# A change to a kernel

A Trainium2 kernel in Tile. Each change is traced through the code before it is run; then its result is given, and at the end why.

## The inputs

From the reference program:

~~~python
D_MODEL = 1024
BATCH = 1
SEQ = 256
DEPTH = 2
ATT_HEADS = 8
ATT_HEAD_DIM = 64
ATT_WIDTH = ATT_HEADS * ATT_HEAD_DIM
IDX_HEADS = 4
IDX_DIM = 64
TOPK_MAX = 256
Q_BLOCK = 128
M_HEADS = 4
M_HEAD_DIM = 128
M_WIDTH = M_HEADS * M_HEAD_DIM
CHUNK = 128
CONV_K = 4
D_FF = 2816
ROPE_THETA = 10000.0
EPS = 1e-6
IN_SIZES = (ATT_WIDTH, ATT_HEAD_DIM, ATT_HEAD_DIM, IDX_HEADS * IDX_DIM, IDX_DIM, IDX_HEADS, 2 * M_WIDTH, M_WIDTH, M_WIDTH, M_HEADS, M_HEADS)
IN_COLS = ATT_WIDTH + 2 * ATT_HEAD_DIM + IDX_HEADS * IDX_DIM + IDX_DIM + IDX_HEADS + 4 * M_WIDTH + 2 * M_HEADS
HEAD_DIM = 64
BLOCK_Q = 128
NEG_INF = -1e30
NORM_EPS = 1e-6
DA_HEADS = 4
DA_QK = DA_HEADS * 2 * HEAD_DIM
DA_V = DA_HEADS * 2 * HEAD_DIM
GRID_W = 64
NA_HEADS = 4
NA_WIDTH = NA_HEADS * HEAD_DIM
NA_WIN_ROWS = 8
NA_WIN_COLS = 16
DIL_CONFIGS = ((128, 1), (512, 4), (2048, 16))
DIL_GROUPS = 3
DIL_HEADS = 4
DIL_WIDTH = DIL_GROUPS * DIL_HEADS * HEAD_DIM
DIL_OUT = DIL_HEADS * HEAD_DIM
def setup_inputs(seed=0):
    out = dict(first_inputs(seed))
    for name, value in second_inputs(seed + 1).items():
        if name != "x":
            out[name + "_2"] = value
    return out
def setup_inputs(seed=0):
    import zlib
    import numpy as np
    out = dict(_drawn_inputs(seed))
    spreads = {}
    factors = {'conv_b': 3.434,
     'q_norm': 4.907,
     'k_norm': 5.29,
     'm_norm': 2.984,
     'ffn2_norm': 2.941,
     'mix_norm_g_2': 8.0,
     'ffn_norm_g_2': 4.126,
     'da_lambda_2': 5.318,
     'da_subln_g_2': 8.0,
     'na_rpb_2': 8.0,
     'router_group_b_2': 8.0,
     'router_expert_b_2': 6.783,
     'final_norm_g_2': 2.836}
    for name, (base, spread) in spreads.items():
        noise = np.random.default_rng([zlib.crc32(name.encode()), seed]).standard_normal(out[name].shape)
        drawn = base * np.exp(spread * noise) if base else spread * noise
        out[name] = jnp.asarray(drawn.astype(out[name].dtype))
    for name, factor in factors.items():
        out[name] = (out[name] * factor).astype(out[name].dtype)
    return out
~~~

## The kernel

This version passes the check below. Parts that the changes do not touch are left out, as marked.

~~~python
import math
from contextlib import ExitStack
import numpy as np
import concourse.bass as bass
import concourse.tile as tile
from concourse import mybir
F32 = mybir.dt.float32
F32R = mybir.dt.float32r
BF16 = mybir.dt.bfloat16
AF = mybir.ActivationFunctionType
ALU = mybir.AluOpType
S = 256
D = 1024
KT = 8
DFF = 2816
EPS = 1e-6
RING = 5
SPL = 4
BIG = 7
LA = 2
ADA_STEPS = KT + 4
CO = {}
CW = [0, 0, 0]
for _n, _w, _i in (("ident", 128, 0), ("cos2", 128, 1), ("sin2", 128, 1), ("cmask", 256, 1), ("cm_kq", 128, 1),
# ... lines 25 to 27 left out
    CW[_i] += _w
def token_order():
    return np.arange(S).reshape(S // 4, 4).T.reshape(-1)
def constants():
    out = [np.zeros((128, w), np.float32) for w in CW]
    def put(n, a):
        i, o, w = CO[n]
        out[i][:a.shape[0], o:o + w] = a
# ... lines 36 to 53 left out
    cos, sin = np.tile(np.cos(ang[order]).T, (4, 1)), np.tile(np.sin(ang[order]).T, (4, 1))
# ... lines 55 to 65 left out
    put("iota", np.tile(np.arange(64, dtype=np.float32), (128, 2)))
    put("sel4", np.repeat(np.eye(4, dtype=np.float32), 128, axis=1))
    return out
def ap(t, off, dims):
    return bass.AP(tensor=t.tensor, offset=t.offset + off, ap=[list(d) for d in dims])
class Ctx:
    pass
def setup(es, tc, aps):
# ... lines 74 to 77 left out
    c.const = es.enter_context(tc.tile_pool(name="const", bufs=1))
    c.ring = es.enter_context(tc.tile_pool(name="ring", bufs=RING))
    c.spl = es.enter_context(tc.tile_pool(name="spl", bufs=SPL))
    c.xh = c.const.tile([128, KT, S], F32R, name="xh")
    c.xl = c.const.tile([128, KT, S], F32R, name="xl")
    ps = es.enter_context(tc.tile_pool(name="ps", bufs=1, space=bass.MemoryType.PSUM, reuse_waits="tile"))
    c.bank = lambda tag="wk": ps.tile([128, 512], F32, name=tag, bufs=4 if tag == "acc" else 2)
    turn = iter(())
    def either():
        nonlocal turn
        t = next(turn, None)
        if t is None:
            turn = iter(("ax",))
            t = "wk"
        return c.bank(t)
    c.either = either
    load_consts(c, 0, c.const)
    c.ones = c.const.tile([128, 1], F32, name="ones")
    nc.vector.memset(c.ones, 1.0)
    c.nhalf = c.const.tile([128, 32], F32, name="nhalf")
    nc.gpsimd.memset(c.nhalf, -0.5)
    return c
def load_consts(c, i, pool):
    t = pool.tile([128, CW[i]], F32, name=f"cst{i}")
# ... lines 102 to 105 left out
    elif i == 1:
# ... lines 107 to 111 left out
        c.zero4 = pool.tile([4, 128], F32, name="zero4")
        c.nc.gpsimd.memset(c.zero4, 0.0)
    else:
        c.cosf = cv("cosf")
        c.sinf = cv("sinf").rearrange("p (a s) -> p a s", a=2)
        c.dmask = cv("dmask").rearrange("p (t s) -> p t s", t=2)
        c.below16 = pool.tile([128, 128], BF16, name="below16")
        c.nc.vector.tensor_copy(c.below16, cv("below"))
        c.ones16 = pool.tile([128, 1], BF16, name="ones16")
        c.nc.vector.memset(c.ones16, 1.0)
        c.iota = cv("iota")
def mm(c, out, lhsT, rhs, start, stop):
    c.nc.tensor.matmul(out, lhsT, rhs, start=start, stop=stop, skip_group_check=True)
class WStream:
    def __init__(self, c, items):
        self.c, self.items = c, items
        self.ready, self.loaded, self.pos = [], [], 0
        self.then, self.end = None, len(items)
        self.more, self.turn, self.ahead = None, 0, LA
    def load(self, n=1):
        c = self.c
        while n and self.pos < self.end:
            srcs, a, b, step = self.items[self.pos]
            self.pos += 1
            n -= 1
            raw = c.ring.tile([128, 2048], F32, name="raw")
            for src, r0, r1, c0, c1 in srcs:
                c.nc.sync.dma_start(raw[:, :a * b].rearrange("p (a b) -> p a b", a=a)[:, r0:r1, c0:c1], src)
            self.loaded.append((raw, a, b, step))
            if self.then:
                self.then()
    def fill(self, n):
        nc = self.c.nc
        while len([r for r in self.ready if type(r) is tuple]) < n and (self.loaded or self.pos < self.end):
            if not self.loaded:
                self.load()
            raw, a, b, step = self.loaded.pop(0)
            if not step:
                self.ready.append(raw)
                continue
            for r in range(0, a, step):
                o, e = r * b, step * b
                self.turn ^= 1
                pool = self.more if self.more and self.turn else self.c.spl
                pair = pool.tile([128, 2048], F32R, name="pair")
                hi, lo = pair[:, 0:1024], pair[:, 1024:2048]
                nc.scalar.copy(hi[:, :e], raw[:, o:o + e])
                nc.vector.tensor_sub(lo[:, :e], raw[:, o:o + e], hi[:, :e])
                self.ready.append((hi, lo))
    def deeper(self, pool, ahead):
        self.more, self.ahead = pool, ahead
    def get(self):
        self.fill(self.ahead + 1)
        return self.ready.pop(next(i for i, r in enumerate(self.ready) if type(r) is tuple))
    def get_raw(self):
        n = self.ahead + 1
        while all(type(r) is tuple for r in self.ready):
            self.fill(n)
            n += 1
        return self.ready.pop(next(i for i, r in enumerate(self.ready) if type(r) is not tuple))
class Side:
    def __init__(self):
        self.tasks = []
    def add(self, g):
        self.tasks.append(g)
        return g
    def tick(self, n=1):
        for _ in range(n):
            for g in list(self.tasks):
                try:
                    next(g)
                except StopIteration:
                    self.tasks.remove(g)
    def drain(self, g=None):
        while self.tasks if g is None else g in self.tasks:
            self.tick()
def pipe(units, width=2):
    units, active, free = list(units), [], True
# ... lines 190 to 202 left out
def sum_squares(c, eng, ssum, sqs):
    nc = c.nc
    for b in range(4):
        sq = ssum if b == 0 else sqs[b % len(sqs)]
        nc.scalar.square(sq, c.x[:, 2 * b:2 * b + 2])
        if b:
            eng.tensor_add(ssum, ssum, sq)
        yield
class Scaled:
    def __init__(self, c, g):
        self.c, self.g, self.wait = c, g, []
    def done(self, k):
        c = self.c
        c.nc.scalar.activation(c.xh[:, k], c.x[:, k], AF.Copy, scale=self.g[:, k:k + 1])
        self.wait.append(k)
        self.low(2)
    def low(self, left):
        c = self.c
        while len(self.wait) > left:
            k = self.wait.pop(0)
            c.nc.vector.scalar_tensor_tensor(c.xl[:, k], c.x[:, k], self.g[:, k:k + 1], c.xh[:, k], op0=ALU.mult, op1=ALU.subtract)
    def pe(self):
        pass
    def end(self):
        self.low(0)
def norm_steps(c, pool, ssum):
# ... lines 229 to 233 left out
    rc = pool.tile([128, 2], F32, name="rc", bufs=1)
# ... lines 235 to 240 left out
    r = pool.tile([128, S], F32, name="rstd", bufs=1)
    nc.scalar.copy(r, p[:, :S])
    yield rc, r
def ffn_items(wg, wu, wd, extra=()):
    np_ = DFF // 256
    gu = lambda w, p: ([(w[:, p * 256:(p + 1) * 256].rearrange("(k p) c -> p k c", p=128), 0, 8, 0, 256)], 8, 256, 4)
    dn = lambda p: ([(wd[p * 256:(p + 1) * 256, :].rearrange("(k p) c -> p k c", p=128), 0, 2, 0, 1024)], 2, 1024, 1)
    out = []
    for p in range(np_):
        out += [gu(wg, p)] + ([dn(p - 2)] if p > 1 else []) + [gu(wu, p)]
    out += [dn(np_ - 2), dn(np_ - 1)]
    when = ada_ticks()
    for r in reversed(range(len(extra))):
        out.insert(when[(r // 4) * ADA_STEPS + 2 * (r % 4)] // 2 + 1, extra[r])
    return out
def ada_ticks():
    a, b, n = 11, 6 * (DFF // 256) - 4, 3 * ADA_STEPS
    return [a + (b - a) * i // n for i in range(n)]
def ffn(c, ws, pre, extra, xo=None):
    nc, tc = c.nc, c.tc
    NP = DFF // 256
    with ExitStack() as es:
        pool = es.enter_context(tc.tile_pool(name="ffn", bufs=2, reuse_waits="tile"))
        c.ada_tmp = (pool.tile([128, 1024], F32, name="adapart", bufs=1), pool.tile([64, 512], F32, name="adarow", bufs=1))
        ssum = pool.tile([128, 2, S], F32, name="ssum", bufs=1)
        squares = sum_squares(c, nc.gpsimd, ssum, [pool.tile([128, 2, S], F32, name="sq") for _ in range(2)])
        hs = {}
        count, when = 0, ada_ticks()
        def tick():
            nonlocal count
            next(squares, None)
            if count == 2:
                next(squares, None)
            for _ in range(when.count(count)):
                next(extra, None)
            count += 1
# ... lines 277 to 294 left out
        def gate(p):
            gt = pool.tile([128, 512], F32, name="gt")
            nc.vector.tensor_mul(v(gt), v(g_.pop(p)), rstd[:, None, :].to_broadcast([128, 2, S]))
            nc.scalar.activation(gt, gt, AF.Silu)
            return gt
        def up(p, gt):
            ut = pool.tile([128, 512], F32, name="ut", bufs=1)
            nc.vector.tensor_mul(v(ut), v(u_.pop(p)), rstd[:, None, :].to_broadcast([128, 2, S]))
            nc.vector.tensor_mul(ut, ut, gt)
            hh = pool.tile([128, 512], F32R, name="hh", bufs=3)
            hl = pool.tile([128, 512], F32R, name="hl", bufs=3)
            nc.scalar.copy(hh, ut)
            nc.vector.tensor_sub(hl, ut, hh)
            hs[p] = (hh, hl)
        def down(p):
            hh, hl = hs.pop(p)
            for f in range(2):
                hi, lo = ws.get()
                sl = slice(f * 256, f * 256 + 256)
                for m in range(8):
                    o = acc[m // 2][:, (m % 2) * 256:(m % 2) * 256 + 256]
                    w = slice(m * 128, m * 128 + 128)
                    mm(c, o, hi[:, w], hh[:, sl], p == 0 and f == 0 and m % 2 == 0, False)
                    mm(c, o, hi[:, w], hl[:, sl], False, False)
                    mm(c, o, lo[:, w], hh[:, sl], False, False)
                tick()
        def last():
            hh, hl = hs.pop(NP - 1)
            w2 = [ws.get() for _ in range(2)]
# ... lines 324 to 347 left out
        one = pool.tile([128, 1], F32, name="one", bufs=1)
        nc.scalar.activation(one, c.ones, AF.Silu)
        rstd = next(norm)[1]
# ... lines 351 to 362 left out
NEG = -3.0e38
GONE = -3.4028e38
FAR = -1.0e30
# ... lines 366 to 370 left out
    rows = lambda h: slice(h * 512, h * 512 + 512)
    rr = lambda s: s.rearrange("(k p) c -> p k c", p=128)
    def tok(c0):
        return [([(rr(w[rows(h), c0:c0 + 512]), 0, 4, 0, 512)], 4, 512, 2) for h in range(2)]
# ... lines 375 to 416 left out
def pe_t(c, out, in_):
    n = in_.shape[0]
    c.nc.tensor.transpose(out, in_, c.ident[:n, :n])
def swapped(t, dims_before, off=0):
    return bass.AP(tensor=t.tensor, offset=t.offset + off + 32,
                   ap=[list(t.ap[0])] + [list(d) for d in dims_before] + [[-32, 2], [1, 32]])
def mixer1(c, ws, pre, par):
# ... lines 424 to 427 left out
    with tc.tile_pool(name="mix1", bufs=1, reuse_waits="tile") as pool:
        T = lambda shape, name, bufs=1, dt=F32: pool.tile(shape, dt, name=name, bufs=bufs)
        def T4(shape, rest=None):
            t = pool.tile([128, 1024], F32, name="s4", bufs=3)
            n = int(np.prod(shape))
            return t[:, :n]
        P = lambda n: par[:, P1[n][0]:P1[n][0] + P1[n][1]]
# ... lines 435 to 444 left out
        rc, rstd = next(norm)
# ... lines 446 to 453 left out
        def index():
# ... lines 455 to 492 left out
            for t in range(2):
                n = 128 * (t + 1)
                R = T4((4, 256)).rearrange("p (h s) -> p h s", h=4)
# ... lines 496 to 522 left out
        def mgates(res):
            gi = T([128, 2, 8], "gi")
            nc.vector.tensor_add(gi, tb[:, :, 452:460], P("gate_b")[:, None, :].to_broadcast([128, 2, 8]))
            G = T([128, 10, S], "s10")[0:4]
# ... lines 527 to 595 left out
        hs = T([128, 2, 4], "hs")
# ... lines 597 to 624 left out
        def heads(j):
# ... lines 626 to 653 left out
            PT = []
# ... lines 655 to 669 left out
        def attention():
            yield from queries()
            while idx in side.tasks:
                yield
            yield from pipe(heads(j) for j in range(4))
        at = side.add(attention())
# ... lines 676 to 705 left out
        SC = 0.25 * 128 ** -0.5
        sT = []
        Z = T([128, 10, S], "s10").rearrange("p a s -> p (a s)")
        z4 = lambda i: Z[:, i * 512:i * 512 + 512].rearrange("p (h l) -> p h l", h=4)
        C = Z[:, 1536:1536 + 520].rearrange("p (h d) -> p h d", h=4)
# ... lines 711 to 823 left out
def ada_items(w, u):
    return [([(w[k * 256:k * 256 + 256, u * 1024:u * 1024 + 1024].rearrange("(k p) c -> p k c", p=128), 0, 2, 0, 1024)], 2, 1024, 0)
            for k in range(4)]
def silu_c(c, pool, cc):
    nc = c.nc
    cs = pool.tile([128, 8], F32, name="cs", bufs=1)
    nc.scalar.activation(cs, cc, AF.Tanh, scale=0.5)
    nc.vector.scalar_tensor_tensor(cs, cs, 1.0, cc, op0=ALU.add, op1=ALU.mult)
    nc.vector.tensor_scalar(cs, cs, 0.5, None, op0=ALU.mult)
    return cs
def ada(c, ws, cs, part, row, u, par, mod):
    nc = c.nc
    P = lambda n: par[:, P2[n][0]:P2[n][0] + P2[n][1]]
# ... lines 837 to 861 left out
    def halves(base):
        for a in range(2):
            for m in range(4):
                o.extend(range(base + m * 64 + a * 32, base + m * 64 + a * 32 + 32))
# ... lines 866 to 882 left out
def mixer2_items(w, pa_, pn, pd, wout):
# ... lines 884 to 888 left out
    G = 4608
    def proj(mp):
        cs = slice(mp * 256, mp * 256 + 256)
        return ([(rr(pa_[:, cs]), 0, 4, 0, 256), (rr(pn[:, cs]), 4, 6, 0, 256), (rr(pd[:, cs]), 6, 8, 0, 256)], 8, 256, 4)
# ... lines 893 to 900 left out
            out.append(dn(mp - 1))
    return out + [dn(3)]
class Sums:
    def __init__(self, c, pool, extra=None):
        self.c, self.extra = c, extra
        self.ss = pool.tile([128, 2, 3], F32, name="ss", bufs=1)
        self.rc = pool.tile([128, 2], F32, name="rc", bufs=1)
        self.ready, self.seen, self.pt = [], set(), None
    def done(self, k):
        self.ready.append(k)
    def pe(self):
        c, nc = self.c, self.c.nc
        if self.ready and not self.pt:
            self.pt = [c.bank(n) for n in ("ax", "ax", "wk", "wk")]
        for k in self.ready:
            for t in range(2):
                pe_t(c, self.pt[2 * t + k // 4][:, (k % 4) * 128:(k % 4) * 128 + 128], c.x[:, k, t * 128:t * 128 + 128])
            if self.extra:
                self.extra(k)
            self.seen.add(k)
            for i, (a, n) in enumerate(((0, 4), (4, 2), (6, 2))):
                if k in range(a, a + n) and self.seen >= set(range(a, a + n)):
                    junk = c.xl.rearrange("p k s -> p (k s)")
                    for t in range(2):
                        nc.scalar.activation(junk[:, 0:n * 128], self.pt[2 * t + a // 4][:, (a % 4) * 128:(a % 4 + n) * 128],
                                             AF.Square, accum_out=self.ss[:, t, i:i + 1])
        self.ready = []
    def end(self):
        self.pe()
    def rstd(self):
        nc, rc = self.c.nc, self.rc
        nc.vector.tensor_reduce(rc, self.ss, axis=mybir.AxisListType.X, op=ALU.add)
        nc.vector.tensor_scalar(rc, rc, 1.0 / D, EPS, op0=ALU.mult, op1=ALU.add)
        nc.gpsimd.tensor_tensor(rc, rc, self.c.nhalf[:, 0:2], op=ALU.pow)
        return rc
def token_row(c, rc):
    p = c.bank("acc")
    for t in range(2):
        mm(c, p[:, t * 128:t * 128 + 128], rc[:, t:t + 1].to_broadcast([128, 128]), c.ident, True, True)
    return p[:, 0:S]
def norm_mod(c, sums, tmp, G, shift):
    nc = c.nc
    rrow = token_row(c, sums.rstd())
    hs = {}
    for k in range(KT + 1):
        if k < KT:
            hs[k] = tmp()
            nc.vector.scalar_tensor_tensor(hs[k], c.x[:, k], G[:, k:k + 1], rrow, op0=ALU.mult, op1=ALU.mult)
            nc.scalar.activation(c.xh[:, k], hs[k], AF.Identity, bias=shift[:, k:k + 1])
        if k:
            nc.vector.scalar_tensor_tensor(c.xl[:, k - 1], hs.pop(k - 1), shift[:, k - 1:k], c.xh[:, k - 1],
                                           op0=ALU.add, op1=ALU.subtract)
def split(c, hi, lo, src):
    c.nc.scalar.copy(hi, src)
    c.nc.vector.tensor_sub(lo, src, hi)
def mixer2_gain(c, pool, l, par, mod):
    G = pool.tile([128, 8], F32, name=f"G{l}", bufs=1)
    c.nc.vector.scalar_tensor_tensor(G, mod[:, 8:16], 1.0, par[:, P2["mix_g"][0]:P2["mix_g"][0] + 8], op0=ALU.add, op1=ALU.mult)
    return G
def diff_consts(c, pool, par, lam_init):
    nc = c.nc
    T = lambda shape, name: pool.tile(shape, F32, name=name, bufs=1)
    P = lambda n: par[:, P2[n][0]:P2[n][0] + P2[n][1]]
# ... lines 964 to 974 left out
def mixer2(c, ws, sums, pre, par, mod, bias_ap, G, lam_init, after_att, prepare):
# ... lines 976 to 982 left out
    keep = es.enter_context(tc.tile_pool(name="m2k", bufs=1, reuse_waits="tile"))
    oh, ol = {}, {}
    for n, k in (("a", 4), ("n", 2), ("d", 2)):
        oh[n] = keep.tile([128, k, S], F32R, name="oh" + n)
        ol[n] = keep.tile([128, k, S], F32R, name="ol" + n)
    gts = {}
    def gate_items(mp):
        for b in range(3):
            g = gts[mp, b] = keep.tile([128, 512], F32, name="gate", bufs=6)
            proj_feat(c, ws, tick, lambda p: nc.scalar.activation(g, p, AF.Tanh, scale=0.5))
    with tc.tile_pool(name="m2a", bufs=1, reuse_waits="tile") as pool:
        T = lambda shape, name, bufs=1, dt=F32: pool.tile(shape, dt, name=name, bufs=bufs)
        norm_mod(c, sums, lambda: T([128, 512], "e", 6)[:, 0:S], G, mod[:, 0:8])
        lam, gs = diff_consts(c, pool, par, lam_init)
        def rot(name, scale):
            def done(p):
                p = p.rearrange("p (a s) -> p a s", a=2)
                r = T([128, 2, S], "rot", 10)
                u = T([128, 2, S], "nm", 3)
                ps = bass.AP(tensor=p.tensor, offset=p.offset + S, ap=[list(p.ap[0]), [-S, 2], [1, S]])
                nc.vector.scalar_tensor_tensor(r, p, scale, c.cosf[:, None, :].to_broadcast([128, 2, S]),
                                               op0=ALU.mult, op1=ALU.mult)
                nc.vector.scalar_tensor_tensor(u, ps, scale, c.sinf, op0=ALU.mult, op1=ALU.mult)
                nc.vector.tensor_add(r, r, u)
                have[name] = r
            proj_feat(c, ws, tick, done)
        def values(name):
            def done(ps):
                v = T([128, 2, 512], name[0:1] + "v", 1 if name == "av" else 2)
                nc.scalar.copy(v[:, 0], ps[0])
                nc.vector.tensor_copy(v[:, 1], ps[1])
                have[name] = v
            proj_tok(c, ws, 512, tick, done)
        def plain(name, scale):
            def done(p):
                r = T([128, 2, S], "rot", 10)
                nc.scalar.activation(r.rearrange("p a s -> p (a s)"), p, AF.Copy, scale=scale)
                have[name] = r
            proj_feat(c, ws, tick, done)
        have = {}
        def wait(*names):
            while not all(n in have for n in names):
                yield
        def diff(g):
            yield from wait(("q", g), ("k", g))
            yield
            q, k = have["q", g], have["k", g]
# ... lines 1030 to 1045 left out
            for m in range(4):
# ... lines 1047 to 1050 left out
                if m == 1:
                    yield
            yield from wait("av")
            yield "next"
            PT = []
# ... lines 1056 to 1098 left out
        def dilated(t):
            yield from wait(*[(n, g) for n in "qk" for g in range(2, 5)])
            lg = [pa() for _ in range(4)]
            ts = slice(t * 128, t * 128 + 128)
# ... lines 1103 to 1116 left out
            for h in range(4):
# ... lines 1118 to 1120 left out
                if h == 1:
                    yield
            yield from wait("v0", "v1")
            yield "next"
            nc.vector.reciprocal(sm, sm)
            PT = []
# ... lines 1127 to 1153 left out
        def neigh(j):
            yield from wait("qn", "kn")
            if not nab:
                for h in range(4):
# ... lines 1158 to 1183 left out
            PT = []
# ... lines 1185 to 1201 left out
        SQ = 0.125
        at = side.add(pipe([diff(0), diff(1), dilated(0), dilated(1), neigh(0), neigh(1)]))
# ... lines 1204 to 1218 left out
    def merge(mp):
# ... lines 1220 to 1237 left out
        mh = keep.tile([128, 512], F32R, name="mh", bufs=2)
        ml = keep.tile([128, 512], F32R, name="ml", bufs=2)
# ... lines 1240 to 1242 left out
    def down(mp, mh, ml):
        for f in range(2):
            hi, lo = ws.get()
            sl = slice(f * 256, f * 256 + 256)
            for m in range(8):
                o = acc[m // 2][:, (m % 2) * 256:(m % 2) * 256 + 256]
                w = slice(m * 128, m * 128 + 128)
                mm(c, o, hi[:, w], mh[:, sl], mp == 0 and f == 0 and m % 2 == 0, False)
                mm(c, o, hi[:, w], ml[:, sl], False, False)
                mm(c, o, lo[:, w], mh[:, sl], False, False)
    def last(mh, ml):
        w2 = [ws.get() for _ in range(2)]
        for b in range(4):
# ... lines 1256 to 1279 left out
def na_bias(rpb):
    H = rpb.shape[0]
    pos = np.arange(S)
    r, cl = pos // 64, pos % 64
    lo = np.clip(cl - 8, 0, 48)
    dr = r[None, :] - r[:, None] + 7
    dc = cl[None, :] - cl[:, None] + 15
    ok = (cl[None, :] >= lo[:, None]) & (cl[None, :] < lo[:, None] + 16)
    b = rpb[:, dr, np.where(ok, dc, 0)]
    b = np.where(ok[None], b, np.float32(-1.0e30)).astype(rpb.dtype)
    b = b[:, token_order()][:, :, token_order()]
    return np.ascontiguousarray(b.reshape(H, 2, 128, S).transpose(2, 0, 1, 3))
NE = 32
CAP = 64
I32 = mybir.dt.int32
U32 = mybir.dt.uint32
class ExpertSlots:
    def __init__(self, c, w1, w3, w2, big):
        self.c = c
        self.w = (w1, w3, w2)
        u, d = [[[(n, e, i) for i in range(m)] for e in range(NE)] for n, m in (("u", 4), ("d", 2))]
        seq = list(u[0])
        for e in range(1, NE - 1):
            seq += u[e] + d[e - 1]
        self.seq = seq + d[NE - 2] + u[NE - 1] + d[NE - 1]
        b = [big] * BIG
        turn = [c.ring] * RING + [c.spl] * SPL + b
        n, rest = divmod(len(self.seq) - BIG, len(turn))
        self.pools = b + turn * n + ([c.spl] * SPL + b)[:rest]
        self.slots = len(turn)
        self.tiles, self.pos, self.used = {}, 0, 0
    def fetch(self, kind, e, i, t):
        nc = self.c.nc
        w1, w3, w2 = self.w
        if kind == "u":
            v = t.rearrange("p (k a c) -> p k a c", k=2, a=2)
            for a, w in enumerate((w1, w3)):
                nc.sync.dma_start(v[:, :, a], w[e, i * 256:i * 256 + 256].rearrange("(k p) c -> p k c", p=128))
        else:
            nc.sync.dma_start(t.rearrange("p (k c) -> p k c", k=2),
                              w2[e, i * 256:i * 256 + 256].rearrange("(k p) c -> p k c", p=128))
    def pump(self, limit=None):
        n = self.used + (self.slots if limit is None else limit)
        while self.pos < min(n, len(self.seq)):
            pool = self.pools[self.pos]
            t = pool.tile([128, 2048], F32R, name="pair").bitcast(F32) if pool is self.c.spl else pool.tile([128, 2048], F32, name="raw")
            self.fetch(*self.seq[self.pos], t)
            self.tiles[self.seq[self.pos]] = t
            self.pos += 1
    def one(self):
        self.pump(min(self.pos + 1, BIG))
    def get(self, kind, e, i):
        t = self.tiles.pop((kind, e, i))
        return t
    def done(self, n=1):
        self.used += n
        self.pump()
def expert_up(c, p, x, slots, others=iter(())):
    for k in range(KT):
        if k and k % 2 == 0:
            next(others, None)
        v = slots(k // 2).rearrange("p (k a c) -> p k a c", k=2, a=2)
        for h in range(2):
            mm(c, p[64 * h:64 * h + 64, :].rearrange("p (a c) -> p a c", a=2), x[:, k],
               v[:, k % 2, :, 256 * h:256 * h + 256], k == 0, k == KT - 1)
def expert_act(c, pool, p):
    s = pool.tile([128, 256], F32, name="sg", bufs=2)
    c.nc.scalar.activation(s, p[:, 0:256], AF.Silu)
    h = pool.tile([128, 256], F32, name="hm", bufs=2)
    c.nc.vector.tensor_mul(h, s, p[:, 256:512])
    return h
def expert_t(c, pool, h):
    p = c.either()
    for b in range(2):
        pe_t(c, p[:, b * 128:b * 128 + 128], h[:, b * 128:b * 128 + 128])
    t = pool.tile([128, 2, 128], F32, name="ht", bufs=2)
    c.nc.scalar.copy(t, p[:, 0:256].rearrange("p (b s) -> p b s", b=2))
    return t
def expert_down(c, pool, ht, slots):
    p = c.either()
    for r in range(4):
        v = slots(r // 2).rearrange("p (k c) -> p k c", k=2)
        for f in range(2):
            mm(c, p[64 * f:64 * f + 64, :], ht[:, r % 2, 64 * (r // 2):64 * (r // 2) + 64],
               v[:, r % 2, 512 * f:512 * f + 512], r == 0, r == 3)
    y = pool.tile([128, 512], F32, name="y", bufs=3)
    c.nc.vector.tensor_copy(y, p)
    return y
def scatter(c, acc, y, st, first, last):
    for f in range(4):
        for h in range(2):
            k = 4 * h + f
            r = slice(64 * h, 64 * h + 64)
            mm(c, acc[k // 2][:, (k % 2) * 256:(k % 2) * 256 + 256], y[r, f * 128:f * 128 + 128], st[r, :],
               first and f % 2 == 0, last)
def weighted(c, pool, posf, wf):
    p = c.either()
    for t in range(2):
        w = pool.tile([128, 128], F32, name="gw", bufs=2)
        c.nc.vector.tensor_scalar(w, c.iota, posf(t), wf(t), op0=ALU.is_equal, op1=ALU.mult)
        pe_t(c, p[:, t * 128:t * 128 + 128], w)
    st = pool.tile([128, S], F32, name="st", bufs=3)
    c.nc.scalar.copy(st, p[:, 0:S])
    return st
def affine(c, on_act, out, in_, scale, shift):
    if on_act:
        c.nc.scalar.activation(out, in_, AF.Identity, scale=scale, bias=shift)
    else:
        c.nc.vector.tensor_scalar(out, in_, scale, shift, op0=ALU.mult, op1=ALU.add)
def router_weights(c, pool, par, mod, wr, rcol, G):
    nc = c.nc
    P = lambda n: par[:, P2[n][0]:P2[n][0] + P2[n][1]]
    nc.vector.scalar_tensor_tensor(G, mod[:, 32:40], 1.0, P("ffn_g"), op0=ALU.add, op1=ALU.mult)
    p = c.either()
    for k in range(KT):
        mm(c, p[:, 0:36], mod[:, 24 + k:25 + k].to_broadcast([128, 128]), wr[:, k], k == 0, k == KT - 1)
    nc.vector.tensor_add(rcol, p[:, 0:36], P("rb"))
    nc.vector.tensor_mul(wr, wr, G[:, :, None].to_broadcast([128, KT, 36]))
class Routed(Sums):
    def __init__(self, c, pool, wr):
        super().__init__(c, pool, self.route)
        self.wr, self.logits, self.n = wr, None, 0
    def route(self, k):
        c = self.c
        if self.logits is None:
            self.logits = c.bank("acc")
        for t in range(2):
            mm(c, self.logits[:, t * 36:t * 36 + 36], c.x[:, k, t * 128:t * 128 + 128], self.wr[:, k],
               self.n == 0 and t == 0, self.n == KT - 1)
        self.n += 1
def moe(c, pool, es_, sums, pre, mod, rcol, G, more, ahead, over):
    nc, tc = c.nc, c.tc
    pw = c.either
    T = lambda shape, name, bufs=1, dt=F32: pool.tile(shape, dt, name=name, bufs=bufs)
    X = mybir.AxisListType.X
    V = nc.vector
# ... lines 1416 to 1418 left out
    rc, pt, pl = sums.rstd(), sums.pt, sums.logits
    L = T([128, 2, 36], "L")
# ... lines 1421 to 1425 left out
    def onehot(v, n, name):
        m = T([128, 2], name + "m")
        V.tensor_reduce(m, v, axis=X, op=ALU.max)
        mb = m[:, :, None].to_broadcast([128, 2, n])
        e = T([128, 2, n], name + "e")
        V.tensor_tensor(e, v, mb, op=ALU.is_equal)
        V.scalar_tensor_tensor(e, e, -64.0, c.iota[:, None, 0:n].to_broadcast([128, 2, n]), op0=ALU.mult, op1=ALU.add)
        f = T([128, 2], name + "f")
        V.tensor_reduce(f, e, axis=X, op=ALU.min)
        V.tensor_tensor(e, e, f[:, :, None].to_broadcast([128, 2, n]), op=ALU.is_equal)
        return e, m
# ... lines 1437 to 1461 left out
    def lows(b):
        for t in range(2):
            o = slice(b * 512, b * 512 + 512)
            V.scalar_tensor_tensor(hl[:, t, o], pt[2 * t + b], rc[:, t:t + 1], hh[:, t, o], op0=ALU.mult, op1=ALU.subtract)
# ... lines 1466 to 1469 left out
    def onehots(g):
        r = []
        for t in range(2):
            o = T([128, 4, CAP], "Gt", 4, F32R)
            V.tensor_tensor(o, c.iota[:, None, 0:CAP].to_broadcast([128, 4, CAP]),
                            pos[:, t, 4 * g:4 * g + 4, None].to_broadcast([128, 4, CAP]), op=ALU.is_equal)
            r.append(o)
        return r
    def gather(gt, n, xe):
        per = 512 // n
        for b in range(KT // per):
            p = pw()
            for j in range(per):
                k = b * per + j
                o = p[:, j * n:(j + 1) * n]
                for t in range(2):
                    g = gt[t].rearrange("p e s -> p (e s)") if n == 256 else gt[t]
                    mm(c, o, hh[:, t, k * 128:k * 128 + 128], g, j == 0 and t == 0, False)
                    mm(c, o, hl[:, t, k * 128:k * 128 + 128], g, False, t == 1)
            for j in range(per):
                k = b * per + j
                affine(c, j % 2, xe[:, k], p[:, j * n:(j + 1) * n], G[:, k:k + 1], shift[:, k:k + 1])
            yield
# ... lines 1493 to 1507 left out
    V.tensor_mul(w2, d, w1)
    wm = T([128, 2, 32], "wm")
    V.tensor_mul(f32(oh[0]), f32(oh[0]), w1[:, :, None].to_broadcast([128, 2, 32]))
    V.tensor_mul(f32(oh[1]), f32(oh[1]), w2[:, :, None].to_broadcast([128, 2, 32]))
    V.tensor_add(wm, f32(oh[0]), f32(oh[1]))
    acc = [c.bank("acc") for _ in range(4)]
    xe = {0: T([128, KT, 256], "xe", 2)}
    first = gather(gt, 256, xe[0])
    next(first)
    next(first)
    nxt = iter(())
    hms, sts, ys = {}, {}, {}
    def finish(e):
        ht = expert_t(c, pool, hms.pop(e))
        if e - 1 in ys:
            yield from spread(e - 1)
        dt_ = [es_.get("d", e, i) for i in range(2)]
        ys[e] = expert_down(c, pool, ht, lambda i: dt_[i])
        es_.done(2)
    def spread(e):
        scatter(c, acc, ys.pop(e), sts.pop(e), e == 0, e == NE - 1)
        yield
    every = lambda g: [None for _ in g]
    for e in range(NE):
        if e % 4 == 0 and e + 4 < NE:
            gt = onehots(e // 4 + 1)
            xe[e // 4 + 1] = T([128, KT, 256], "xe", 2)
            nxt = gather(gt, 256, xe[e // 4 + 1])
        if e == NE - 1:
            every(finish(e - 1))
            first = spread(e - 1)
        tiles = [es_.get("u", e, i) for i in range(4)]
        up = pw()
        expert_up(c, up, xe[e // 4][:, :, (e % 4) * CAP:(e % 4 + 1) * CAP], lambda i: tiles[i], first)
        es_.done(4)
        sts[e] = weighted(c, pool, lambda t: pos[:, t, e:e + 1], lambda t: wm[:, t, e:e + 1])
        hms[e] = expert_act(c, pool, up)
        next(nxt, None)
        if 0 < e < NE - 1:
            every(finish(e - 1))
    more()
    every(finish(NE - 1))
    ahead()
    every(spread(NE - 1))
    over(acc, mosti, pos, wm)
    for k in (0, 4, 1, 5, 2, 6, 3, 7):
        V.scalar_tensor_tensor(c.x[:, k], acc[k // 2][:, (k % 2) * 256:(k % 2) * 256 + 256], mod[:, 40 + k:41 + k],
                               c.x[:, k], op0=ALU.mult, op1=ALU.add)
        pre.done(k)
    pre.end()
def overflow(c, pool, big, w1, w3, w2, acc, mosti, pos, wm, mod, G):
    nc, tc = c.nc, c.tc
    hh = c.xh.rearrange("p k s -> p (k s)").rearrange("p (t d) -> p t d", t=2)
    hl = c.xl.rearrange("p k s -> p (k s)").rearrange("p (t d) -> p t d", t=2)
    n = nc.values_load(mosti[0:1, 0:1], min_val=0, max_val=S)
    with tc.If(n > CAP):
        with tc.For_i(0, NE, 1) as e:
            tiles = [big.tile([128, 2048], F32, name="raw") for _ in range(6)]
            for i in range(4):
                v = tiles[i].rearrange("p (k a c) -> p k a c", k=2, a=2)
                for a, w in enumerate((w1, w3)):
                    nc.sync.dma_start(v[:, :, a], w[bass.ds(e, 1), i * 256:i * 256 + 256].rearrange("o (k p) c -> p (o k) c", p=128))
            for i in range(2):
                nc.sync.dma_start(tiles[4 + i].rearrange("p (k c) -> p k c", k=2),
                                  w2[bass.ds(e, 1), i * 256:i * 256 + 256].rearrange("o (k p) c -> p (o k) c", p=128))
            for r in range(1, S // CAP):
                pr = pool.tile([128, 2], F32, name="pr", bufs=2)
                nc.vector.tensor_scalar(pr, pos[:, :, 0], -float(CAP * r), None, op0=ALU.add)
                p = c.either()
                gt = []
                for t in range(2):
                    g = pool.tile([128, 4, CAP], F32R, name="Gt", bufs=4)[:, 0]
                    nc.vector.tensor_scalar(g, c.iota[:, 0:CAP], pr[:, t:t + 1], None, op0=ALU.is_equal)
                    gt.append(g)
                for k in range(KT):
                    o = p[:, k * CAP:(k + 1) * CAP]
                    for t in range(2):
                        mm(c, o, hh[:, t, k * 128:k * 128 + 128], gt[t], k == 0 and t == 0, False)
                        mm(c, o, hl[:, t, k * 128:k * 128 + 128], gt[t], False, t == 1)
                xe = pool.tile([128, KT, 256], F32, name="xe", bufs=2)[:, :, 0:CAP]
                for k in range(KT):
                    affine(c, k % 2, xe[:, k], p[:, k * CAP:(k + 1) * CAP], G[:, k:k + 1], mod[:, 24 + k:25 + k])
                up = c.either()
                expert_up(c, up, xe, lambda i: tiles[i])
                ht = expert_t(c, pool, expert_act(c, pool, up))
                y = expert_down(c, pool, ht, lambda i: tiles[4 + i])
                st = weighted(c, pool, lambda t: pr[:, t:t + 1], lambda t: wm[:, t, 0:1])
                scatter(c, acc, y, st, False, True)
            for a in (pos, wm):
                tmp = pool.tile([128, 2, 32], F32, name="shift", bufs=2)
                nc.vector.tensor_copy(tmp[:, :, 0:31], a[:, :, 1:32])
                nc.vector.tensor_copy(a[:, :, 0:31], tmp[:, :, 0:31])
PG = dict(ffn1=0, mix=16, ffn2=32, final=48, c=56)
def program(tc, a):
    nc = tc.nc
    with ExitStack() as es:
        c = setup(es, tc, a)
        K = c.const
        fs = es.enter_context(ExitStack())
        pool = fs.enter_context(tc.tile_pool(name="first", bufs=1, side="right", reuse_waits="tile"))
        c.x = pool.tile([128, KT, S], F32, name="x0")
        g = K.tile([128, 64], F32, name="gains")
        nc.sync.dma_start(g, a["gains"])
        for b in range(4):
            nc.sync.dma_start(c.x[:, 2 * b:2 * b + 2], a["x"][:, 2 * b:2 * b + 2])
        gain = lambda n, l=0: g[:, PG[n] + 8 * l:PG[n] + 8 * l + 8]
        par2 = [K.tile([128, P2W], F32, name=f"par2_{l}") for l in range(2)]
        mod = [K.tile([128, 48], F32, name=f"mod{l}") for l in range(2)]
# ... lines 1616 to 1623 left out
        for l in range(2):
            items += mixer2_items(a["w_in_2"][l], a["w_proj_a_2"][l], a["w_proj_n_2"][l], a["w_proj_d_2"][l], a["w_out_2"][l])
            ends.append(len(items))
        ws = WStream(c, items)
        ws.end = ends[0]
        par1 = [pool.tile([128, P1W], F32, name="par1", bufs=1)]
# ... lines 1630 to 1634 left out
        def ada_steps(j):
            for l in range(2 if j == 3 else 0):
                m2c.append(mixer2_gain(c, second, l, par2[l], mod[l]))
            for l, u in units[3 * j:3 * j + 3]:
                yield from ada(c, ws, cs, *c.ada_tmp, u, par2[l], mod[l])
        pre = Scaled(c, gain("ffn1"))
# ... lines 1641 to 1643 left out
        for l in range(2):
            if l:
                par1 = [pool.tile([128, P1W], F32, name="par1", bufs=1)]
            nc.gpsimd.dma_start(par1[0], a["par1"][l])
            ffn(c, ws, Scaled(c, gain("mix", l)), ada_steps(2 * l))
            mixer1(c, ws, Scaled(c, gain("ffn2", l)), par1[0])
            pre, xo = Scaled(c, gain("ffn1", 1)), None
            if l:
                second = es.enter_context(tc.tile_pool(name="second", bufs=1, reuse_waits="tile"))
                xo = second.tile([128, KT, S], F32, name="x2")
                load_consts(c, 2, second)
                wr = second.tile([128, 2, KT, 36], F32, name="wr")
                nc.gpsimd.dma_start(wr, a["w_router"])
                rg = [second.tile([128, KT], F32, name=f"rg{i}") for i in range(2)]
                rcol = [second.tile([128, 36], F32, name=f"rcol{i}") for i in range(2)]
                pre = Sums(c, second)
            ffn(c, ws, pre, ada_steps(2 * l + 1), xo)
        fs.close()
        for l in range(2):
            w1, w3, w2 = (a[n][l] for n in ("expert_w1_2", "expert_w3_2", "expert_w2_2"))
            with ExitStack() as le:
                st = {}
                def open_slots():
                    big = le.enter_context(tc.tile_pool(name="big", bufs=BIG, side="right", reuse_waits="tile"))
                    st["big"] = big
                    st["ex"] = ExpertSlots(c, w1, w3, w2, big)
                    ws.then = st["ex"].one
                routed = Routed(c, second, wr[:, l])
                mixer2(c, ws, pre, routed, par2[l], mod[l], a["na_bias"][l], m2c[l], 0.8 - 0.6 * math.exp(-0.3 * l), open_slots,
                       lambda: router_weights(c, second, par2[l], mod[l], wr[:, l], rcol[l], rg[l]))
                ws.then = None
                st["ex"].pump()
                with tc.tile_pool(name="moe", bufs=1, reuse_waits="tile") as pool:
                    def more():
                        ws.end = ends[-1]
                        ws.load(RING)
                    pre = Sums(c, second)
                    moe(c, pool, st["ex"], routed, pre, mod[l], rcol[l], rg[l], more, lambda: ws.fill(LA + 1),
                        lambda *r: overflow(c, pool, st["big"], w1, w3, w2, *r, mod[l], rg[l]))
        with tc.tile_pool(name="last", bufs=2, reuse_waits="tile") as pool:
            rrow = token_row(c, pre.rstd())
            for b in range(4):
                y = pool.tile([128, 2, S], F32, name="yo")
                for i in range(2):
                    k = 2 * b + i
                    nc.vector.scalar_tensor_tensor(y[:, i], c.x[:, k], gain("final")[:, k:k + 1], rrow, op0=ALU.mult, op1=ALU.mult)
                nc.sync.dma_start(a["out"][:, 2 * b:2 * b + 2], y)
def lay_out(v):
    c_ = np.ascontiguousarray
    rows = lambda t: np.broadcast_to(t.reshape(1, -1), (128, t.size))
    cols = lambda t: t.reshape(-1, 128).T
    halves = lambda t: np.concatenate([t[32:], t[:32]])
    o = {}
    o["x"] = c_(v["x"][0].T.reshape(KT, 128, S).transpose(1, 0, 2))
    o["gains"] = c_(np.concatenate([cols(v["ffn1_norm"]), cols(v["mix_norm"]), cols(v["ffn2_norm"]),
                                    cols(v["final_norm_g_2"]), cols(v["c_2"])], 1))
    o["par1"] = c_(np.stack([np.concatenate([
        rows(v["gate_b"][l]), rows(v["q_norm"][l]), rows(halves(v["q_norm"][l])), rows(v["k_norm"][l]),
        rows(halves(v["k_norm"][l])), rows(v["m_norm"][l]),
        v["conv_w"][l][:, 0, :].reshape(4, 8, 128).transpose(2, 1, 0).reshape(128, 32), cols(v["conv_b"][l])], 1)
        for l in range(2)]))
    o["par2"] = c_(np.stack([np.concatenate([
        cols(v["mix_norm_g_2"][l]), cols(v["ffn_norm_g_2"][l]), cols(v["ada_b_2"][l]), rows(v["da_subln_g_2"][l]),
        rows(v["da_lambda_2"][l]), rows(v["router_group_b_2"][l]), rows(v["router_expert_b_2"][l]), cols(v["c_2"])], 1)
        for l in range(2)]))
    o["w_router"] = c_(np.concatenate([v["router_group_w_2"], v["router_expert_w_2"]], 2)
                       .reshape(2, KT, 128, 36).transpose(2, 0, 1, 3))
    o["w_if"] = c_(v["w_in"][:, :, 3012:3020].reshape(2, KT, 128, 8).transpose(0, 2, 1, 3))
    o["w_in_2"] = c_(v["w_in_2"][:, :, mixer2_order()])
    o["na_bias"] = np.stack([na_bias(v["na_rpb_2"][l]) for l in range(2)])
    o["ada_w"] = v["ada_w_2"]
    for n in ("ffn1_w_gate", "ffn1_w_up", "ffn1_w_down", "ffn2_w_gate", "ffn2_w_up", "ffn2_w_down", "w_in", "w_out",
              "w_proj_a_2", "w_proj_n_2", "w_proj_d_2", "w_out_2", "expert_w1_2", "expert_w3_2", "expert_w2_2"):
        o[n] = c_(v[n])
    for i, t in enumerate(constants()):
        o[f"cst{i}"] = t
    return o
def lay_back(out):
    y = np.empty((1, S, D), out.dtype)
    y[0, token_order()] = out.transpose(1, 0, 2).reshape(D, S).T
    return y
def kernel(**inputs):
    import concourse.bacc as bacc
    from concourse.bass_utils import run_bass_kernel_spmd
    arrays = lay_out({n: np.asarray(t) for n, t in inputs.items()})
    nc = bacc.Bacc("TRN2", target_bir_lowering=False, num_devices=1)
    a = {n: nc.dram_tensor(f"in_{n}", t.shape, mybir.dt.from_np(t.dtype), kind="ExternalInput").ap()
         for n, t in arrays.items()}
    a["out"] = nc.dram_tensor("out", (128, KT, S), F32, kind="ExternalOutput").ap()
    with tile.TileContext(nc) as tc:
        program(tc, a)
    r = run_bass_kernel_spmd(nc, [{f"in_{n}": t for n, t in arrays.items()}], core_ids=[0])
    out = r.results[0]["out"]
    return lay_back(out)
~~~

## The check

Each version is built for the chip and then run in the instruction-level simulator with its race detector on. The run must end, and the outputs must be finite and agree with the reference within bounds. A version can fail by a data race, a semaphore race, a deadlock, NaN or inf, wrong values, a read of memory that it has not written, or a refusal by the build. The simulator fills memory that was never written with NaN and refuses most reads of bytes that still belong to an earlier tile. Tile gives a tile its slot at its first write; tiles of one tag take their slots in the order in which the code first writes them, while other ready work may be reordered; a deadlock over slots is found when the kernel is built. The race detector takes semaphore waits and drains, with what follows from them, as order. Queue order serves between TensorE's matmuls and transposes, except in the row-tile case below; on another engine it does not order a compute instruction's write after an earlier compute instruction's read, whatever the distance. It also counts as data races, when nothing orders them, two engines on one PSUM bank and 32-partition quadrant, reads included; two matmuls from different row tiles of one tiling mode into one bank and quadrant; and two Pool instructions in which different Q7 cores both read or both write the same 16 partitions, the cores being counted from each operand's start partition. A wait on an engine's compute instruction covers its earlier compute instructions. Most reads of SBUF or PSUM bytes last written under another tensor's name are refused, padding included.

## Change 1, to the kernel above

~~~diff
--- before.py
+++ after.py
@@ -901,9 +901,9 @@
             out.append(dn(mp - 1))
     return out + [dn(3)]
 class Sums:
-    def __init__(self, c, pool, extra=None):
-        self.c, self.extra = c, extra
-        self.ss = pool.tile([128, 2, 3], F32, name="ss", bufs=1)
+    def __init__(self, c, pool, extra=None, groups=((0, 4), (4, 2), (6, 2))):
+        self.c, self.extra, self.groups = c, extra, groups
+        self.ss = pool.tile([128, 2, len(groups)], F32, name=f"ss{len(groups)}", bufs=1)
         self.rc = pool.tile([128, 2], F32, name="rc", bufs=1)
         self.ready, self.seen, self.pt = [], set(), None
     def done(self, k):
@@ -918,7 +918,7 @@
             if self.extra:
                 self.extra(k)
             self.seen.add(k)
-            for i, (a, n) in enumerate(((0, 4), (4, 2), (6, 2))):
+            for i, (a, n) in enumerate(self.groups):
                 if k in range(a, a + n) and self.seen >= set(range(a, a + n)):
                     junk = c.xl.rearrange("p k s -> p (k s)")
                     for t in range(2):
@@ -1518,24 +1518,23 @@
     nxt = iter(())
     hms, sts, ys = {}, {}, {}
     def finish(e):
+        if e == NE - 1:
+            spread(e - 1)
         ht = expert_t(c, pool, hms.pop(e))
         if e - 1 in ys:
-            yield from spread(e - 1)
+            spread(e - 1)
         dt_ = [es_.get("d", e, i) for i in range(2)]
         ys[e] = expert_down(c, pool, ht, lambda i: dt_[i])
         es_.done(2)
     def spread(e):
         scatter(c, acc, ys.pop(e), sts.pop(e), e == 0, e == NE - 1)
-        yield
-    every = lambda g: [None for _ in g]
     for e in range(NE):
         if e % 4 == 0 and e + 4 < NE:
             gt = onehots(e // 4 + 1)
             xe[e // 4 + 1] = T([128, KT, 256], "xe", 2)
             nxt = gather(gt, 256, xe[e // 4 + 1])
         if e == NE - 1:
-            every(finish(e - 1))
-            first = spread(e - 1)
+            finish(e - 1)
         tiles = [es_.get("u", e, i) for i in range(4)]
         up = pw()
         expert_up(c, up, xe[e // 4][:, :, (e % 4) * CAP:(e % 4 + 1) * CAP], lambda i: tiles[i], first)
@@ -1544,12 +1543,12 @@
         hms[e] = expert_act(c, pool, up)
         next(nxt, None)
         if 0 < e < NE - 1:
-            every(finish(e - 1))
+            finish(e - 1)
     more()
-    every(finish(NE - 1))
+    finish(NE - 1)
     ahead()
-    every(spread(NE - 1))
     over(acc, mosti, pos, wm)
+    spread(NE - 1)
     for k in (0, 4, 1, 5, 2, 6, 3, 7):
         V.scalar_tensor_tensor(c.x[:, k], acc[k // 2][:, (k % 2) * 256:(k % 2) * 256 + 256], mod[:, 40 + k:41 + k],
                                c.x[:, k], op0=ALU.mult, op1=ALU.add)
@@ -1597,7 +1596,7 @@
                 tmp = pool.tile([128, 2, 32], F32, name="shift", bufs=2)
                 nc.vector.tensor_copy(tmp[:, :, 0:31], a[:, :, 1:32])
                 nc.vector.tensor_copy(a[:, :, 0:31], tmp[:, :, 0:31])
-PG = dict(ffn1=0, mix=16, ffn2=32, final=48, c=56)
+PG = dict(ffn1=0, mix=16, ffn2=32, c=48)
 def program(tc, a):
     nc = tc.nc
     with ExitStack() as es:
@@ -1606,7 +1605,7 @@
         fs = es.enter_context(ExitStack())
         pool = fs.enter_context(tc.tile_pool(name="first", bufs=1, side="right", reuse_waits="tile"))
         c.x = pool.tile([128, KT, S], F32, name="x0")
-        g = K.tile([128, 64], F32, name="gains")
+        g = K.tile([128, 56], F32, name="gains")
         nc.sync.dma_start(g, a["gains"])
         for b in range(4):
             nc.sync.dma_start(c.x[:, 2 * b:2 * b + 2], a["x"][:, 2 * b:2 * b + 2])
@@ -1673,21 +1672,24 @@
                        lambda: router_weights(c, second, par2[l], mod[l], wr[:, l], rcol[l], rg[l]))
                 ws.then = None
                 st["ex"].pump()
+                if l:
+                    final = c.dmask.rearrange("p t s -> p (t s)")
+                    nc.gpsimd.dma_start(final, a["final"])
                 with tc.tile_pool(name="moe", bufs=1, reuse_waits="tile") as pool:
                     def more():
                         ws.end = ends[-1]
                         ws.load(RING)
-                    pre = Sums(c, second)
+                    pre = Sums(c, second, groups=((0, 2), (4, 2), (2, 2), (6, 2)))
                     moe(c, pool, st["ex"], routed, pre, mod[l], rcol[l], rg[l], more, lambda: ws.fill(LA + 1),
                         lambda *r: overflow(c, pool, st["big"], w1, w3, w2, *r, mod[l], rg[l]))
-        with tc.tile_pool(name="last", bufs=2, reuse_waits="tile") as pool:
-            rrow = token_row(c, pre.rstd())
-            for b in range(4):
-                y = pool.tile([128, 2, S], F32, name="yo")
-                for i in range(2):
-                    k = 2 * b + i
-                    nc.vector.scalar_tensor_tensor(y[:, i], c.x[:, k], gain("final")[:, k:k + 1], rrow, op0=ALU.mult, op1=ALU.mult)
-                nc.sync.dma_start(a["out"][:, 2 * b:2 * b + 2], y)
+        rc = pre.rstd()
+        with tc.tile_pool(name="last", bufs=4, reuse_waits="tile") as pool:
+            for t in range(2):
+                for h in range(2):
+                    y = pool.tile([128, 512], F32, name="yo")
+                    hs = slice(h * 512, h * 512 + 512)
+                    nc.vector.scalar_tensor_tensor(y, pre.pt[2 * t + h], rc[:, t:t + 1], final[:, hs], op0=ALU.mult, op1=ALU.mult)
+                    nc.sync.dma_start(a["out"][t, :, hs], y)
 def lay_out(v):
     c_ = np.ascontiguousarray
     rows = lambda t: np.broadcast_to(t.reshape(1, -1), (128, t.size))
@@ -1696,7 +1698,8 @@
     o = {}
     o["x"] = c_(v["x"][0].T.reshape(KT, 128, S).transpose(1, 0, 2))
     o["gains"] = c_(np.concatenate([cols(v["ffn1_norm"]), cols(v["mix_norm"]), cols(v["ffn2_norm"]),
-                                    cols(v["final_norm_g_2"]), cols(v["c_2"])], 1))
+                                    cols(v["c_2"])], 1))
+    o["final"] = c_(rows(v["final_norm_g_2"]))
     o["par1"] = c_(np.stack([np.concatenate([
         rows(v["gate_b"][l]), rows(v["q_norm"][l]), rows(halves(v["q_norm"][l])), rows(v["k_norm"][l]),
         rows(halves(v["k_norm"][l])), rows(v["m_norm"][l]),
@@ -1720,7 +1723,7 @@
     return o
 def lay_back(out):
     y = np.empty((1, S, D), out.dtype)
-    y[0, token_order()] = out.transpose(1, 0, 2).reshape(D, S).T
+    y[0, token_order()] = out.reshape(S, D)
     return y
 def kernel(**inputs):
     import concourse.bacc as bacc
@@ -1729,7 +1732,7 @@
     nc = bacc.Bacc("TRN2", target_bir_lowering=False, num_devices=1)
     a = {n: nc.dram_tensor(f"in_{n}", t.shape, mybir.dt.from_np(t.dtype), kind="ExternalInput").ap()
          for n, t in arrays.items()}
-    a["out"] = nc.dram_tensor("out", (128, KT, S), F32, kind="ExternalOutput").ap()
+    a["out"] = nc.dram_tensor("out", (2, 128, D), F32, kind="ExternalOutput").ap()
     with tile.TileContext(nc) as tc:
         program(tc, a)
     r = run_bass_kernel_spmd(nc, [{f"in_{n}": t for n, t in arrays.items()}], core_ids=[0])
~~~

### Trace

1. Hunks in order.
 - `Sums.__init__`: new `groups`; `ss` becomes `[128, 2, len(groups)]` with tag `ss3` or `ss4`.
 - `Sums.pe`: loops over `self.groups`.
 - `moe`: `finish` and `spread` become plain functions. At the last expert, `spread(30)` moves into `finish(31)`, and `over(...)` moves ahead of `spread(31)`. Touches `acc` and tags `y`, `st`.
 - `PG`, `gains`: the final gain leaves, `c` moves to column 48, width 56.
 - `program`: a gpsimd DMA puts `a["final"]` into the bytes of `c.dmask`; the end of `moe` uses four groups; the output stage reads `pre.pt` directly.
 - `lay_out`, `lay_back`, `a["out"]`: new input `final`, output `(2, 128, D)`.

2. Group arithmetic. `pre.done(k)` only appends and `pre.end()` calls `pe()`, so `ready` is 0,4,1,5,2,6,3,7. With groups (0,2),(4,2),(2,2),(6,2): k=1 completes group 0, k=5 group 1, k=3 group 2, k=7 group 3. For (2,2), `a // 4` is 0 and the columns are `(2)*128:(4)*128`, that is 256:512 of `pt[2t]`, where k=2 and k=3 were transposed. For (6,2) it is 256:512 of `pt[2t+1]`. Every `ss[:, t, i]`, i=0..3, is written once for each t. `tensor_reduce` over X turns [128,2,4] into [128,2], so the sum covers all 1024 features.

3. Does the earlier Square on `pt[2t]` collide with the transpose of k=2 into the same bank? ScalarE reads columns 0:256 while TensorE is due to write 256:384. The Trainium skill's PSUM page says different columns of one bank and quadrant still collide. Both accesses are on one PSUM tile, and Tile's bank tracker serialises two engines on one bank within a tensor. The transpose waits for the Square, so the cost is time. The junk output is `c.xl[0:256]` in flattened form, in the same F32R tile; its earlier readers (the gathers through `hl`, overflow included) are tracked accesses.

4. Tags. `ss3` serves the first `Sums` and both `Routed`; `ss4` serves the two `pre` of the MoE. For `ss4`, layer 0's tile is read by `rstd` in layer 1's `norm_mod`, and layer 1's tile is first written at the end of layer 1's `moe`. Each slot is free before the next first write. `rc` keeps one slot: layer 1's routed `rc` is last read inside `moe`, before the final `rstd` writes. Growth is some tens of bytes, against 32 saved in `gains`.

5. Expert loop. `first` is `gather(gt, 256, xe[0])` with 512 // 256 = 2 per block, so four blocks. Two `next` calls precede the loop and `expert_up` for e=0 calls `next` at k=2,4,6: blocks 2, 3, then exhausted. At e=31 `others` is therefore an exhausted generator and `next(others, None)` does nothing.
 - e=0: `0 < e` is false; `hms[0]` stays.
 - e=1: `finish(0)`; `0 == 31` is false, `-1 in ys` is false; `ys[0]` made.
 - e=2: `finish(1)` spreads 0 with `first=True`, which starts `acc`.
 - e=16: `finish(15)` spreads 14.
 - e=30: `finish(29)` spreads 28.
 - e=31: `finish(30)` spreads 29 and makes `ys[30]` before `expert_up`; then `sts[31]`, `hms[31]`.
 - After: `finish(31)` runs `spread(30)`, then `30 in ys` is false, then `ys[31]`.
 - Finally `spread(31)`. Each expert is scattered once and nothing is popped twice. `get("d", ...)` keeps its order and `done(2)` still follows each.

6. Accumulation with `over` before `spread(31)`. Overflow scatters with `first=False, last=True`, then `spread(31)` scatters with `first=False`. The PSUM page says `last_mm` has no observable effect, and the bits of `acc` were set by expert 0 and later, so both orders add. The banks stay split by row tile: h=0 goes to `acc[0..1]`, h=1 to `acc[2..3]`, so no two row tiles share a bank.

7. Does overflow disturb what expert 31 still needs? It shifts `pos` and `wm` in place, but `weighted` for 31 was issued in the loop at e=31, so `sts[31]` already holds its weights. `ys[31]` is also made before `over`. Overflow itself reads `hh`, `hl`, `pos`, `wm`, none of which `spread(31)` writes.

8. Do the held tiles starve the overflow body? `st` and `y` have `bufs=3`. Now `sts[31]` and `ys[31]` are live across the `If`, and the body writes three `st` and three `y` (r=1,2,3) in each trip.
 - Two slots remain in each tag. r=1 takes one, r=2 the other, and r=3 must reuse the one r=1 had; `scatter(c, acc, y, st, False, True)` at the end of r=1 is the last reader of r=1's pair.
 - Were slots to be handed out in strict rotation, the third tile could fall on expert 31's slot, whose reader comes after the block, and the build would find a cycle. Tile's scheduler allocates from a pool of free slots, so the r=1 slot serves and expert 31's slot is not needed. The question closes on that allocation, and it remains the most delicate point.
 - `sg`, `hm`, `ht`, `gw` hold nothing across the block: `hms.pop(31)` and its transpose precede it. The `raw` tiles of `big` are unchanged.

9. The gain columns: 16 + 16 + 16 + 8 = 56, so `c` at 48:56 matches `lay_out` and the tile. The printed use of `gain("final")` is removed; left-out lines of `program` cannot be checked.

10. The DMA into `c.dmask`. `a["final"]` is [128, 1024] fp32. `dmask` is a slice of `cst2` with t=2; its width is set in left-out lines, so s=512 is not printed. It fits `dilated`, which takes four banks, `lg = [pa() for _ in range(4)]`, for four heads at 512 columns each. The bytes belong to the same tile `cst2`, so no foreign name is read. The layer-1 mask reads are traced before the DMA, and Tile orders it after them. Only layer 1 loads it, after the last `mixer2`. Dtypes are equal, so a gpsimd DMA needs no cast.

11. The final stage. `pre.pt[2t+h]` holds x transposed: token t*128+p, feature h*512+(k%4)*128+f. The last writers are the transposes and `ps` is still open; after layer 1 nothing else takes a bank. `scalar_tensor_tensor(y, pt, rc[:, t:t+1], final[:, hs], mult, mult)` has one PSUM tensor input and one SBUF tensor, with `rc` a pointer scalar, which VectorE may take. ScalarE's Squares on the same banks precede `rc` through `ss`. The four `yo` tiles have four slots in a pool opened after `moe` closes. The result is x·rstd·gain, as before.

12. The output. `a["out"][t, :, hs]` is [128, 512], matching `y`; the four blocks cover (2, 128, 1024) once. `out.reshape(S, D)` gives row t*128+p and the feature in natural order. The old layout gave the same matrix after its transpose, so `y[0, token_order()]` assigns the same tokens.

13. Weighing. No certain fault is found. The riskiest new access is the held pair `ys[31]`, `sts[31]` across the overflow block, closed by the r=1 scatter that frees a slot. Second is the `dmask` width, which rests on left-out lines. The forecast is that the version passes.

Verdict before the run: it passes the check (chance of passing: 84 in 100).

### Result

The version deadlocked.

~~~text
DeadlockException: Deadlock detected!
Tile y_16966 (needed by I-16854, BassTileConditionalBlock from kernel.py::1562) is waiting for a slot of tag 'y' (without tag= or offset=, a tile's tag is its name) of pool 'moe' (bufs=3); only 1 of that tag's slots is held (by y_16826), but this control-flow block can't start until as many are free as its body uses.
If the tiles on a line above must be live at the same time, raise bufs= for their tag or give some of them another tag.
  line 1736, in kernel: with tile.TileContext(nc) as tc:
~~~

## Trying a fix

The block at `with tc.If(n > CAP):` cannot start until as many `y` slots are free as its body uses. `range(1, S // CAP)` runs r = 1, 2, 3, and each `expert_down` writes one `y`: three tiles against `bufs=3`. The one held slot, `y_16826`, fits `ys[31]`: `finish(NE - 1)` makes it, and its only reader, `spread(NE - 1)`, now stands after `over(...)`. Block and reader wait for each other; freeing r=1's slot inside the body comes too late. Moving `over` ahead of `spread` set this off. `sts[31]` holds one of three `st` slots likewise, though the message names only `y`. A repair must release both before the block. Restoring that order does so; a fourth slot for each tag would cost 3 KiB per partition.

~~~diff
--- before.py
+++ after.py
@@ -1548,6 +1548,6 @@
     finish(NE - 1)
     ahead()
+    spread(NE - 1)
     over(acc, mosti, pos, wm)
-    spread(NE - 1)
     for k in (0, 4, 1, 5, 2, 6, 3, 7):
         V.scalar_tensor_tensor(c.x[:, k], acc[k // 2][:, (k % 2) * 256:(k % 2) * 256 + 256], mod[:, 40 + k:41 + k],
~~~

With `spread(NE - 1)` first, the last readers of `ys[31]` and `sts[31]` precede the block, so all three slots of `y` and of `st` can be free at its start, as in the passing kernel. The patch adds no tile and no bytes, and overflow still adds into `acc`. What remains is a fault that the deadlock hid: the width of `c.dmask`, likely 1024, rests on left-out lines, and the output stage has not yet run. Passing is likely. Chance of passing: 88 in 100.

The patched version passed the check.

The run confirms that restoring `spread(NE - 1)` before `over(...)` removes the deadlock and that the output stage passes; it was not run on a chip. The patch cures the fault and gives up one part of the change, the late last scatter. "A repair must release both before the block" is too strong: the message itself offers more `bufs=` or another tag. The `c.dmask` width was a guess at left-out lines; `st` was not tested alone.

## Why change 1 failed

The rule that decides comes from the message: a control-flow block can't start until, for a tag such as `y` whose tiles its body makes itself, as many slots are free as its body uses. The scatter held back by the change cannot slip ahead of the block, because both add into `acc`. Before the change, `every(spread(NE - 1))` stood before `over`, so the last readers of `y` and `st` came first and every slot could be free.

On a chip. The build stops while the instructions are being ordered, so no program exists and nothing reaches a chip.

The trace in hindsight. Step 8 went wrong. It found the right pair and counted the body's tiles against the two slots left. It then closed with "the r=1 slot serves and expert 31's slot is not needed", assuming that the block could start with two slots free.

Slots that the body itself would release do not count at its entry. Strict rotation, the only danger the step considered, is not what the message reports. The printed code gave the warning: three trips, `bufs=3`, and a reader moved past the block.

Step 7 counted it as a point in favour that `ys[31]` was made before `over`; this is correct for values, but it is the hold that blocks. Step 13 repeated the same closing.

To carry over. When a change keeps a tile that the block itself does not use live across a control-flow block, such as this `If`, count the slots of its tag that the tiles made in the block's whole body use and require that many free at entry. The count cannot exceed the tag's `bufs`: the body that passes writes six `Gt` tiles over its three trips on four slots, so slots are reused inside it. But with three `y` tiles on three slots the block asked for all three, and reuse between the trips did not spare one.
